# A change to a kernel

A Trainium2 kernel in Tile for eight cores. Each change is traced through the code before it is run; then its result is given, and at the end why.

## The inputs

From the reference program:

~~~python
D_MODEL = 1024
BATCH = 1
SEQ = 1024
DEPTH = 1
LRU_WIDTH = D_MODEL
LRU_HEADS = 16
LRU_BLOCK = LRU_WIDTH // LRU_HEADS
CONV_WIDTH = 4
CONV_LEFT = 2
RGLRU_C = 8.0
N_DIR = 2
N_HEADS = 16
N_KV_HEADS = 4
HEAD_DIM = 64
GROUP = N_HEADS // N_KV_HEADS
WINDOW = 128
BLOCK = 128
D_FF = ((8 * D_MODEL // 3 + 255) // 256) * 256
N_BRANCH = 2
Q_W = N_HEADS * HEAD_DIM
KV_W = N_KV_HEADS * HEAD_DIM
IN_W = 2 * LRU_WIDTH + Q_W + 2 * KV_W + N_BRANCH * D_MODEL
EPS = 1e-6
NEG_INF = -1e30
kernel_name = "hybrid_rglru_swa_gated_encoder"
_drawn_inputs = setup_float32
def setup_float32(seed: int = 0) -> dict:
    key = jax.random.key(0)
    ks = jax.random.split(key, 20)
    f32 = jnp.float32
    x = jax.random.normal(ks[0], (BATCH, SEQ, D_MODEL), f32)
    norm_mix_g = 1.0 + 0.05 * jax.random.normal(ks[1], (DEPTH, D_MODEL), f32)
    w_in = jax.random.normal(ks[2], (DEPTH, D_MODEL, IN_W), f32) * D_MODEL ** -0.5
    b_gate = 0.01 * jax.random.normal(ks[3], (DEPTH, N_BRANCH * D_MODEL), f32)
    conv_w = jax.random.normal(ks[4], (DEPTH, CONV_WIDTH, LRU_WIDTH), f32) * CONV_WIDTH ** -0.5
    conv_b = 0.01 * jax.random.normal(ks[5], (DEPTH, LRU_WIDTH), f32)
    u = jax.random.uniform(ks[6], (DEPTH, N_DIR, LRU_WIDTH), f32, minval=0.9, maxval=0.999)
    p = u ** (1.0 / RGLRU_C)
    lru_lambda = jnp.log(p) - jnp.log1p(-p)
    lru_wa = jax.random.normal(ks[7], (DEPTH, N_DIR, LRU_HEADS, LRU_BLOCK, LRU_BLOCK), f32) * LRU_BLOCK ** -0.5
    lru_ba = 0.01 * jax.random.normal(ks[8], (DEPTH, N_DIR, LRU_WIDTH), f32)
    lru_wx = jax.random.normal(ks[9], (DEPTH, N_DIR, LRU_HEADS, LRU_BLOCK, LRU_BLOCK), f32) * LRU_BLOCK ** -0.5
    lru_bx = 0.01 * jax.random.normal(ks[10], (DEPTH, N_DIR, LRU_WIDTH), f32)
    attn_sink = 0.5 * jax.random.normal(ks[11], (DEPTH, N_HEADS), f32)
    w_out = jax.random.normal(ks[12], (DEPTH, D_MODEL, D_MODEL), f32) * D_MODEL ** -0.5
    norm_ffn_g = 1.0 + 0.05 * jax.random.normal(ks[13], (DEPTH, D_MODEL), f32)
    w_ffn_in = jax.random.normal(ks[14], (DEPTH, D_MODEL, 2 * D_FF), f32) * D_MODEL ** -0.5
    w_ffn_out = jax.random.normal(ks[15], (DEPTH, D_FF, D_MODEL), f32) * D_FF ** -0.5
    norm_final_g = 1.0 + 0.05 * jax.random.normal(ks[16], (D_MODEL,), f32)
    return {"x": x, "norm_mix_g": norm_mix_g, "w_in": w_in, "b_gate": b_gate,
            "conv_w": conv_w, "conv_b": conv_b, "lru_lambda": lru_lambda,
            "lru_wa": lru_wa, "lru_ba": lru_ba, "lru_wx": lru_wx, "lru_bx": lru_bx,
            "attn_sink": attn_sink, "w_out": w_out, "norm_ffn_g": norm_ffn_g,
            "w_ffn_in": w_ffn_in, "w_ffn_out": w_ffn_out, "norm_final_g": norm_final_g}
def setup_float32(seed=0):
    import zlib
    import numpy as np
    out = dict(_drawn_inputs(seed))
    spreads = {}
    factors = {'b_gate': 40.222, 'lru_ba': 64.0, 'lru_bx': 50.899, 'attn_sink': 5.651}
    for name, (base, spread) in spreads.items():
        noise = np.random.default_rng([zlib.crc32(name.encode()), seed]).standard_normal(out[name].shape)
        drawn = base * np.exp(spread * noise) if base else spread * noise
        out[name] = __import__('jax').numpy.asarray(drawn.astype(out[name].dtype))
    for name, factor in factors.items():
        out[name] = (out[name] * factor).astype(out[name].dtype)
    return out
def setup_inputs():
    return {k: jnp.asarray(v).astype(jnp.bfloat16) for k, v in setup_float32(0).items()}
~~~

## The kernel

This version passes the check below.

~~~python
import numpy as np
import ml_dtypes
import concourse.bass as bass
import concourse.tile as tile
from concourse import mybir, dve_ops
F32 = mybir.dt.float32
BF = mybir.dt.bfloat16
ACT = mybir.ActivationFunctionType
ALU = mybir.AluOpType
ALL8 = ("core_a", "core_b", "hbm")
D = 1024
S = 1024
FF = 2816
EPS = 1e-6
GROUPS = [list(range(8))]
def input_shard_spec():
    return {
        "conv_w": (None, None, ALL8),
        "conv_b": (None, ALL8),
        "lru_lambda": (None, None, ALL8),
        "lru_wa": (None, None, ALL8, None, None),
        "lru_wx": (None, None, ALL8, None, None),
        "lru_ba": (None, None, ALL8),
        "lru_bx": (None, None, ALL8),
        "attn_sink": (None, ALL8),
    }
def _bias_table():
    q = np.arange(128)
    k = np.arange(384)
    dist = np.abs(q[:, None] + 128 - k[None, :]).astype(np.float64)
    slopes = np.exp2(-8.0 * (np.arange(16) + 1.0) / 16)
    out = -slopes[:, None, None] * dist[None]
    out = np.where(dist[None] <= 128, out, -1e30)
    return out.astype(np.float32).reshape(8, 2, 128, 384).transpose(0, 2, 1, 3).copy()
def kernel(tc: tile.TileContext, ins: dict, outs: list) -> None:
    nc = tc.nc
    out = outs[0]
    x = ins["x"]
    w_in = ins["w_in"]
    pid = nc.partition_id()
    ident_d = nc.inline_tensor(np.eye(128).astype(ml_dtypes.bfloat16), name="ident_tab")
    bias_d = nc.inline_tensor(_bias_table().reshape(1024, 768), name="bias_tab")
    def vcopy(o, i):
        nc.vector.tensor_copy(o, i)
    with (
        tc.tile_pool(name="wts", bufs=1) as wts,
        tc.tile_pool(name="const", bufs=1) as cst,
        tc.tile_pool(name="mm", bufs=4, space=bass.MemoryType.PSUM) as pmm,
        tc.tile_pool(name="pst", bufs=2, space=bass.MemoryType.PSUM) as pst,
        tc.tile_pool(name="psv", bufs=2, space=bass.MemoryType.PSUM) as psv,
    ):
        wfi_v = ins["w_ffn_in"][0].rearrange("(k p) c -> p k c", p=128)
        chunks = [(0, 512), (512, 512), (1024, 512), (1536, 512), (2048, 512), (2560, 256)]
        wfi = {}
        def wfi_load(pool, c):
            c0, n = chunks[c]
            loads = []
            for gu in range(2):
                t = pool.tile([128, 8, n], BF, name=f"wfi{c}_{gu}")
                loads.append(nc.sync.dma_start(out=t[:], in_=wfi_v[:, :, gu * FF + c0:gu * FF + c0 + n]))
                wfi[c, gu] = t
            return loads
        wout = wts.tile([128, 8, D], BF, name="wout")
        ident = cst.tile([128, 128], BF, name="ident")
        eps_t = cst.tile([128, 1], F32, name="eps_t")
        vec = cst.tile([128, 32], F32, name="vec")
        xown = cst.tile([128, D], BF, name="xown")
        gfin = cst.tile([128, D], BF, name="gfin")
        mrg = cst.tile([128, 8, 128], BF, name="mrg")
        mall = cst.tile([128, 8, 128], BF, name="mall")
        with (
            tc.tile_pool(name="p1", bufs=1) as p1,
            tc.manual_schedule(engines={mybir.EngineType.PE, mybir.EngineType.Activation}),
        ):
            xT = p1.tile([128, 8, S], BF, name="xT")
            wt = {n: p1.tile([128, 8, 128], BF, name="w" + n) for n in ("u", "g", "q", "kv", "z0", "z1")}
            bias = p1.tile([128, 2, 384], F32, name="bias")
            win_v = w_in[0].rearrange("(k p) c -> p k c", p=128)
            def wload(n, off, w=128, lo=0):
                nc.sync.dma_start(out=wt[n][:, :, lo:lo + w], in_=win_v[:, :, bass.ds(off, w)])
            rows = p1.tile([32, 128], BF, name="rows")
            nc.vector.memset(rows[:], 0.0)
            nc.vector.memset(eps_t[:], EPS)
            g = nc.gpsimd
            sc = nc.scalar
            sc.dma_start(out=ident[:], in_=ident_d[:, :])
            nc.scalar.preload_act_table_set("natural_log_exp_and_others")
            sc.dma_start(out=rows[0:8, :], in_=ins["norm_mix_g"][0].rearrange("(k p) -> k p", p=128))
            sc.dma_start(out=rows[21:23, :], in_=ins["lru_lambda"][0])
            sc.dma_start(out=rows[16:20, :], in_=ins["conv_w"][0])
            sc.dma_start(out=rows[20:21, :], in_=ins["conv_b"][:, :])
            g.dma_start(out=rows[23:25, :], in_=ins["lru_ba"][0])
            g.dma_start(out=rows[25:27, :], in_=ins["lru_bx"][0])
            g.dma_start(out=rows[27:29, :], in_=ins["b_gate"][0].rearrange("(b c) -> b c", b=2)[:, bass.ds(pid * 128, 128)])
            sc.dma_start(out=rows[8:16, :], in_=ins["norm_ffn_g"][0].rearrange("(k p) -> k p", p=128))
            xts = []
            def xload(t):
                xt = p1.tile([128, D], BF, name="xt", tag="xt", bufs=8)
                nc.sync.dma_start(out=xt[:], in_=x[0, t * 128:(t + 1) * 128, :])
                xts.append(xt)
            for t in range(6):
                xload(t)
            wload("u", pid * 128)
            xload(6)
            xload(7)
            gw = {}
            for d in range(2):
                for nm in ("a", "x"):
                    t = p1.tile([128, 128], BF, name=f"gw{nm}{d}")
                    nc.gpsimd.memset(t[:], 0.0)
                    for h in range(2):
                        g.dma_start(out=t[64 * h:64 * h + 64, 64 * h:64 * h + 64], in_=ins["lru_w" + nm][0, d, h])
                    gw[nm, d] = t
            sink = p1.tile([128, 2], BF, name="sink")
            g.dma_start(out=sink[:], in_=ins["attn_sink"][0].unsqueeze(0).to_broadcast([128, 2]))
            g.dma_start(out=gfin[:], in_=ins["norm_final_g"][:].unsqueeze(0).to_broadcast([128, D]))
            wload("g", pid * 128 + 1024)
            wload("q", pid * 128 + 2048)
            wload("kv", (pid // 2) * 64 + 3072, 64, 0)
            wload("kv", (pid // 2) * 64 + 3328, 64, 64)
            nc.sync.dma_start(out=bias[:].rearrange("p h k -> p (h k)"), in_=bias_d[bass.ds(pid * 128, 128), :])
            wload("z0", pid * 128 + 3584)
            wload("z1", pid * 128 + 4608)
            nc.sync.dma_start(out=xown[:], in_=x[0, bass.ds(pid * 128, 128), :])
            nc.sync.dma_start(out=wout[:], in_=ins["w_out"][0].rearrange("(k p) c -> p k c", p=128))
            for c in range(4):
                wfi_load(wts, c)
            pv_ = pst.tile([128, 32], BF, name="pvec", tag="pt")
            nc.tensor.transpose(pv_[:], rows[:], ident[0:32, 0:32])
            nc.vector.tensor_copy(vec[:], pv_[:])
            gmix = lambda k: vec[:, k:k + 1]
            hb = p1.tile([128, 6], F32, name="hb")
            sp = p1.tile([128, 8], F32, name="sp")
            c4 = p1.tile([128, 4], F32, name="c4")
            nsink = p1.tile([128, 2], F32, name="nsink")
            cdiag = [p1.tile([128, 128], BF, name=f"cd{k}") for k in range(4)]
            ss = p1.tile([128, 8], F32, name="ss")
            rstd = p1.tile([128, 8], F32, name="rstd")
            u = p1.tile([128, S + 8], BF, name="u")
            nc.vector.memset(u[:, 0:2], 0.0)
            nc.vector.memset(u[:, S + 2:S + 8], 0.0)
            def mmtile():
                return pmm.tile([128, 512], F32, name="ps", tag="mm")
            def proj(n, half):
                ps = mmtile()
                for k in range(8):
                    nc.tensor.matmul(ps[:], wt[n][:, k, :], xT[:, k, half * 512:half * 512 + 512],
                                     start=(k == 0), stop=(k == 7))
                return ps
            def u_proj(h):
                ps = proj("u", h)
                nc.scalar.activation(u[:, 2 + 512 * h:514 + 512 * h], ps[:], ACT.Copy)
            def stats(pr):
                ta = 2 * pr
                sq = p1.tile([128, D], BF, name="sq", tag="sq", bufs=2)
                nc.scalar.activation(sq[:], xts[ta][:], ACT.Square, accum_out=ss[:, ta:ta + 1])
                sq = p1.tile([128, D], BF, name="sq", tag="sq", bufs=2)
                nc.vector.custom_op(dve_ops.TENSOR_TENSOR_REDUCE, out=sq[:], in0=xts[ta + 1][:], in1=xts[ta + 1][:],
                                    s0=0.0, s1=1.0, accum_out=ss[:, ta + 1:ta + 2])
                rs = rstd[:, ta:ta + 2]
                nc.scalar.activation(rs, ss[:, ta:ta + 2], ACT.Ln, scale=1.0 / D, bias=eps_t[:])
                nc.scalar.activation(rs, rs, ACT.Exp, scale=-0.5)
                for t in (ta, ta + 1):
                    xs = p1.tile([128, D], BF, name="xs", tag="xs", bufs=4)
                    nc.vector.tensor_scalar_mul(xs[:], xts[t][:], rstd[:, t:t + 1])
                    xss.append(xs)
            xss = []
            xbanks = {}
            def x_transposes(t):
                if t % 4 == 0:
                    xbanks[t // 4] = [pmm.tile([128, 2, 512], BF, name="xps", tag="mm") for i in range(4)]
                tt = t % 4
                for k in range(8):
                    nc.tensor.transpose(xbanks[t // 4][k // 2][:, k % 2, tt * 128:tt * 128 + 128],
                                        xss[t][:, k * 128:k * 128 + 128], ident[:])
            def x_evac(half):
                for k in range(8):
                    dst = xT[:, k, half * 512:half * 512 + 512]
                    src = xbanks[half][k // 2][:, k % 2, :]
                    if k % 2 == 1:
                        nc.scalar.activation(dst, src, ACT.Copy, scale=gmix(k))
                    else:
                        nc.vector.tensor_scalar_mul(dst, src, gmix(k))
            stats(0)
            x_transposes(0)
            x_transposes(1)
            stats(1)
            x_transposes(2)
            x_transposes(3)
            stats(2)
            x_evac(0)
            stats(3)
            u_proj(0)
            for t in range(4, 8):
                x_transposes(t)
            x_evac(1)
            nc.scalar.activation(sp[:, 0:2], vec[:, 21:23], ACT.Abs)
            nc.scalar.activation(sp[:, 0:2], sp[:, 0:2], ACT.Exp, scale=-1.0)
            nc.scalar.activation(sp[:, 0:2], sp[:, 0:2], ACT.Ln, bias=1.0)
            nc.gpsimd.tensor_scalar(sp[:, 2:4], vec[:, 21:23], -1.0, 0.0, ALU.mult, ALU.max)
            nc.gpsimd.tensor_tensor(sp[:, 4:6], sp[:, 0:2], sp[:, 2:4], ALU.add)
            nc.gpsimd.tensor_scalar_mul(c4[:, 0:2], sp[:, 4:6], 4.0)
            nc.gpsimd.tensor_scalar_mul(c4[:, 2:4], sp[:, 4:6], -4.0)
            nc.gpsimd.tensor_scalar_mul(hb[:], vec[:, 23:29], 0.5)
            nc.gpsimd.tensor_scalar_mul(nsink[:], sink[:], -1.0)
            for k in range(4):
                nc.gpsimd.tensor_scalar_mul(cdiag[k][:], ident[:], vec[:, 16 + k:17 + k])
            u_proj(1)
            nc.scalar.preload_act_table_set("gelu_apprx_tanh_and_others")
            G = p1.tile([128, S], BF, name="G", tag="xt", bufs=8)
            t0 = p1.tile([128, S], BF, name="t0", tag="xt", bufs=8)
            t1 = p1.tile([128, S], BF, name="t1", tag="xt", bufs=8)
            uc = p1.tile([128, S], BF, name="uc")
            hsl = [slice(0, 512), slice(512, 1024)]
            def g_proj(h):
                ps = proj("g", h)
                nc.scalar.activation(G[:, hsl[h]], ps[:], ACT.Gelu_apprx_tanh)
            def conv(h):
                ps = mmtile()
                for k in range(4):
                    nc.tensor.matmul(ps[:], cdiag[k][:], u[:, 512 * h + k:512 * h + k + 512], start=(k == 0), stop=(k == 3))
                nc.scalar.activation(uc[:, hsl[h]], ps[:], ACT.Identity, bias=vec[:, 20:21])
            tr = [p1.tile([128, S], F32, name=f"tr{d}", tag="tr", bufs=2) for d in range(2)]
            iu = [p1.tile([128, S], BF, name=f"iu{d}") for d in range(2)]
            ti = [p1.tile([128, S], BF, name=f"ti{d}") for d in range(2)]
            a = [p1.tile([128, S], F32, name=f"a{d}") for d in range(2)]
            th = [p1.tile([128, S], F32, name=f"th{d}") for d in range(2)]
            def gate(d, h):
                sl = hsl[h]
                ps = mmtile()
                nc.tensor.matmul(ps[:], gw["a", d][:], uc[:, sl], start=True, stop=True)
                nc.scalar.activation(tr[d][:, sl], ps[:], ACT.Tanh, scale=0.5, bias=hb[:, d:d + 1])
                ps = mmtile()
                nc.tensor.matmul(ps[:], gw["x", d][:], uc[:, sl], start=True, stop=True)
                nc.scalar.activation(ti[d][:, sl], ps[:], ACT.Tanh, scale=0.5, bias=hb[:, 2 + d:3 + d])
                nc.vector.tensor_scalar_add(ti[d][:, sl], ti[d][:, sl], 1.0)
                nc.gpsimd.tensor_tensor(iu[d][:, sl], ti[d][:, sl], uc[:, sl], ALU.mult)
            conv(0)
            conv(1)
            q = p1.tile([128, S], BF, name="q", tag="xt", bufs=8)
            kk = p1.tile([128, S], BF, name="kk", tag="xt", bufs=8)
            vT = p1.tile([128, S], BF, name="vT", tag="xt", bufs=8)
            vn = p1.tile([128, 8, 64], BF, name="vn")
            def q_proj(h):
                ps = proj("q", h)
                nc.vector.tensor_scalar_mul(q[:, hsl[h]], ps[:], 0.125)
            def kv_proj(h):
                ps = proj("kv", h)
                nc.vector.tensor_copy(kk[0:64, hsl[h]], ps[0:64, :])
                nc.scalar.activation(kk[64:128, hsl[h]], ps[0:64, :], ACT.Copy)
                nc.scalar.activation(vT[64:128, hsl[h]], ps[64:128, :], ACT.Copy, scale=0.5)
            gate(0, 0)
            gate(0, 1)
            nc.scalar.activation(th[0][:], tr[0][:], ACT.Tanh, scale=c4[:, 0:1], bias=c4[:, 0:1])
            q_proj(0)
            gate(1, 0)
            gate(1, 1)
            nc.scalar.activation(th[1][:], tr[1][:], ACT.Tanh, scale=c4[:, 1:2], bias=c4[:, 1:2])
            kv_proj(0)
            g_proj(0)
            g_proj(1)
            nc.scalar.preload_act_table_set("exp_and_others")
            for d in range(2):
                a2 = p1.tile([128, S], F32, name=f"a2{d}", tag="tr", bufs=2)
                nc.scalar.activation(a[d][:], tr[d][:], ACT.Exp, scale=c4[:, 2 + d:3 + d], bias=c4[:, 2 + d:3 + d])
                for h in range(2):
                    nc.gpsimd.tensor_tensor(a2[:, hsl[h]], a[d][:, hsl[h]], a[d][:, hsl[h]], ALU.mult)
                    nc.vector.scalar_tensor_tensor(th[d][:, hsl[h]], a2[:, hsl[h]], 1.0, th[d][:, hsl[h]], ALU.add, ALU.mult)
                if d == 0:
                    q_proj(1)
                    kv_proj(1)
            pvt = pst.tile([128, 8, 64], BF, name="pvt", tag="pt")
            for t in range(8):
                nc.tensor.transpose(pvt[:, t, :], vT[64:128, t * 128:t * 128 + 128], ident[64:128, 64:128])
            nc.vector.tensor_copy(vn[:], pvt[:])
            sneg = [p1.tile([128, 385], F32, name=f"sneg{i}") for i in range(4)]
            for i in range(4):
                nc.gpsimd.tensor_copy(sneg[i][:, 384:385], nsink[:, i % 2:i % 2 + 1])
            nm = p1.tile([128, 16], F32, name="nm")
            den = p1.tile([128, 16], F32, name="den")
            rden = p1.tile([128, 16], F32, name="rden")
            pns, ptss, pos = {}, {}, {}
            def blk(b):
                lo, hi = (1 if b == 0 else 0), (2 if b == 7 else 3)
                return lo, hi, (hi - lo) * 128
            def s_part(b):
                lo, hi, n = blk(b)
                for hd in range(2):
                    j = b * 2 + hd
                    pr = slice(64 * hd, 64 * hd + 64)
                    psS = mmtile()
                    nc.tensor.matmul(psS[:, 0:n], q[pr, b * 128:b * 128 + 128],
                                     kk[pr, (b + lo - 1) * 128:(b + hi - 1) * 128], start=True, stop=True)
                    sn = sneg[(b % 2) * 2 + hd]
                    nc.vector.custom_op(dve_ops.TENSOR_TENSOR_REDUCE_ADD_MIN, out=sn[:, 384 - n:384], in0=psS[:, 0:n],
                                        in1=bias[:, hd, lo * 128:hi * 128], s0=nsink[:, hd:hd + 1], s1=-1.0,
                                        accum_out=nm[:, j:j + 1])
                    p = p1.tile([128, 385], BF, name="p", tag="p", bufs=3)
                    nc.scalar.activation(p[:, 384 - n:385], sn[:, 384 - n:385], ACT.Exp, scale=-1.0, bias=nm[:, j:j + 1],
                                         accum_out=den[:, j:j + 1])
                    nc.vector.reciprocal(rden[:, j:j + 1], den[:, j:j + 1])
                    pn = p1.tile([128, 384], BF, name="pn", tag="pn", bufs=4)
                    nc.vector.tensor_scalar_mul(pn[:, 384 - n:384], p[:, 384 - n:384], rden[:, j:j + 1])
                    pns[j] = pn
            def t_part(b):
                lo, hi, n = blk(b)
                ptp = pst.tile([128, 2, 3, 128], BF, name="ptp", tag="pt")
                pts = p1.tile([128, 2, 3, 128], BF, name="pts", tag="pts", bufs=2)
                nb = hi - lo
                for hd in range(2):
                    for c in range(nb):
                        o = 384 - n + c * 128
                        nc.tensor.transpose(ptp[:, hd, c, :], pns[2 * b + hd][:, o:o + 128], ident[:])
                nc.vector.tensor_copy(pts[:, :, 0:nb, :], ptp[:, :, 0:nb, :])
                ptss[b] = pts
            groups = [(0, 4), (4, 2), (6, 2)]
            yA = p1.tile([128, S], F32, name="yA", tag="tr", bufs=2)
            yb = [p1.tile([128, 512], F32, name="yb", tag="yb", bufs=2) for i in range(2)]
            def v_part(b):
                lo, hi, n = blk(b)
                nb = hi - lo
                gi = [i for i, (s, n_) in enumerate(groups) if s <= b < s + n_][0]
                g0, gn = groups[gi]
                if b == g0:
                    pos[gi] = psv.tile([128, 4, 128], F32, name="po", tag="pv")
                po = pos[gi]
                for hd in range(2):
                    for c in range(nb):
                        nc.tensor.matmul(po[64 * hd:64 * hd + 64, b - g0, :], vn[:, b + lo - 1 + c, :], ptss[b][:, hd, c, :],
                                         start=(c == 0), stop=(c == nb - 1))
                if b == g0 + gn - 1:
                    sl = slice(g0 * 128, (g0 + gn) * 128)
                    y = yb[gi % 2]
                    w = gn * 128
                    nc.vector.scalar_tensor_tensor(y[:, 0:w], t1[:, sl], 1.0, po[:, 0:gn, :].rearrange("p b t -> p (b t)"),
                                                   ALU.add, ALU.mult)
                    nc.vector.tensor_tensor(mrg[:, g0:g0 + gn, :].rearrange("p b t -> p (b t)"), y[:, 0:w], yA[:, sl], ALU.add)
            def z_proj(i, h):
                ps = proj(f"z{i}", h)
                nc.scalar.activation((t0, t1)[i][:, hsl[h]], ps[:], ACT.Tanh, scale=0.5, bias=hb[:, 4 + i:5 + i])
            s_part(0)
            s_part(1)
            z_proj(0, 0)
            t_part(0)
            s_part(2)
            v_part(0)
            z_proj(0, 1)
            t_part(1)
            nc.scalar.preload_act_table_set("sqrt_and_others")
            for d in range(2):
                nc.scalar.activation(th[d][:], th[d][:], ACT.Sqrt, scale=0.0625)
            nc.scalar.preload_act_table_set("exp_and_others")
            tg = G
            nc.vector.tensor_scalar_add(t0[:], t0[:], 1.0)
            nc.gpsimd.tensor_tensor(tg[:], t0[:], G[:], ALU.mult)
            for d in range(2):
                hh = th[d]
                nc.gpsimd.tensor_tensor(hh[:], hh[:], iu[d][:], ALU.mult)
                if d == 0:
                    nc.vector.tensor_tensor_scan(hh[:], a[d][:], hh[:], 0.0, ALU.mult, ALU.add)
                else:
                    nc.vector.tensor_tensor_scan(hh[:, ::-1], a[d][:, ::-1], hh[:, ::-1], 0.0, ALU.mult, ALU.add)
            for h in range(2):
                e = (nc.vector, nc.gpsimd)[h]
                e.tensor_tensor(yA[:, hsl[h]], th[0][:, hsl[h]], th[1][:, hsl[h]], ALU.add)
                e.tensor_tensor(yA[:, hsl[h]], yA[:, hsl[h]], tg[:, hsl[h]], ALU.mult)
            s_part(3)
            v_part(1)
            z_proj(1, 0)
            t_part(2)
            s_part(4)
            v_part(2)
            z_proj(1, 1)
            t_part(3)
            s_part(5)
            v_part(3)
            t_part(4)
            s_part(6)
            v_part(4)
            t_part(5)
            s_part(7)
            v_part(5)
            t_part(6)
            v_part(6)
            t_part(7)
            v_part(7)
        with tc.collective(replica_groups=GROUPS, shared_outs=[mall[:]], sems=1) as cc:
            (recv,) = cc.sems
            inc = cc.remote_dma_broadcast_einops(mall[:], mrg[:], remote_sem=recv, rearrange="R p S f -> S p R f")
            cc.wait_inc(recv, inc, acquire=[mall[:]])
        a2a = cc.last_trigger
        with tc.tile_pool(name="p2", bufs=1) as p2:
            wfo = p2.tile([128, 22, D], BF, name="wfo")
            wfo_v = ins["w_ffn_out"][0].rearrange("(k p) c -> p k c", p=128)
            def wfo_load(k0, k1):
                return [nc.sync.dma_start(out=wfo[:, k0:k1, :], in_=wfo_v[:, k0:k1, :])]
            lds = wfo_load(0, 4) + wfo_load(4, 8) + wfi_load(p2, 4) + wfo_load(8, 12) + wfi_load(p2, 5)
            lds += wfo_load(12, 16) + wfo_load(16, 22)
            for ld in lds:
                tc.add_manual_dep(ld.ins, a2a.ins.name, mybir.DependencyInfo(mybir.DependencyClass.Sync, mybir.DependencyReason.DATA))
            x2 = p2.tile([128, D], F32, name="x2")
            x2b = p2.tile([128, D], BF, name="x2b")
            x2T = p2.tile([128, 8, 128], BF, name="x2T")
            st = p2.tile([128, 8], F32, name="st")
            sq2 = p2.tile([128, D], BF, name="sq2")
            for h in range(2):
                sl = slice(512 * h, 512 * h + 512)
                ps = pmm.tile([128, 512], F32, name="ps", tag="mm")
                for r in range(8):
                    nc.tensor.matmul(ps[:], mall[:, r, :], wout[:, r, sl], start=(r == 0), stop=(r == 7))
                nc.vector.tensor_tensor(x2b[:, sl], ps[:], xown[:, sl], ALU.add)
                nc.vector.tensor_tensor(x2[:, sl], ps[:], xown[:, sl], ALU.add)
                pt2 = pst.tile([128, 4, 128], BF, name="pt2", tag="pt")
                for k in range(4):
                    nc.tensor.transpose(pt2[:, k, :], x2b[:, h * 512 + k * 128:h * 512 + k * 128 + 128], ident[:])
                for k in range(4):
                    nc.vector.tensor_scalar_mul(x2T[:, 4 * h + k, :], pt2[:, k, :], vec[:, 8 + 4 * h + k:9 + 4 * h + k])
            nc.scalar.activation(sq2[:], x2[:], ACT.Square, accum_out=st[:, 0:1])
            nc.scalar.activation(st[:, 1:2], st[:, 0:1], ACT.Sqrt, scale=1.0 / D, bias=eps_t[:])
            nc.vector.reciprocal(st[:, 2:3], st[:, 1:2])
            r2 = st[:, 2:3]
            hT = p2.tile([128, 22, 128], BF, name="hT")
            po2 = [psv.tile([128, 512], F32, name=f"po2{h}", tag="pv") for h in range(2)]
            def ffn_out(c0, n):
                for f in range(c0 // 128, (c0 + n) // 128):
                    for h in range(2):
                        nc.tensor.matmul(po2[h][:], hT[:, f, :], wfo[:, f, 512 * h:512 * h + 512],
                                         start=(f == 0), stop=(f == 21))
            prev = None
            for c, (c0, n) in enumerate(chunks):
                pg = pmm.tile([128, 512], F32, name="pg", tag="mm")
                for k in range(8):
                    nc.tensor.matmul(pg[:, 0:n], x2T[:, k, :], wfi[c, 0][:, k, :], start=(k == 0), stop=(k == 7))
                sg = p2.tile([128, 512], F32, name="sg", tag="sg", bufs=2)
                nc.scalar.activation(sg[:, 0:n], pg[:, 0:n], ACT.Silu, scale=r2)
                pu = pmm.tile([128, 512], F32, name="pu", tag="mm")
                for k in range(8):
                    nc.tensor.matmul(pu[:, 0:n], x2T[:, k, :], wfi[c, 1][:, k, :], start=(k == 0), stop=(k == 7))
                hb_ = p2.tile([128, 512], BF, name="hb_", tag="hb_", bufs=2)
                nc.vector.scalar_tensor_tensor(hb_[:, 0:n], pu[:, 0:n], r2, sg[:, 0:n], ALU.mult, ALU.mult)
                pt2 = pst.tile([128, 4, 128], BF, name="pt2", tag="pt")
                m = n // 128
                for k in range(m):
                    nc.tensor.transpose(pt2[:, k, :], hb_[:, k * 128:k * 128 + 128], ident[:])
                nc.vector.tensor_copy(hT[:, c0 // 128:c0 // 128 + m, :], pt2[:, 0:m, :])
                ffn_out(c0, n)
            x3 = p2.tile([128, D], F32, name="x3")
            for h in range(2):
                sl = slice(512 * h, 512 * h + 512)
                nc.vector.tensor_tensor(x3[:, sl], po2[h][:], x2[:, sl], ALU.add)
                nc.scalar.activation(sq2[:, sl], x3[:, sl], ACT.Square, accum_out=st[:, 3 + h:4 + h])
            nc.vector.tensor_tensor(st[:, 5:6], st[:, 3:4], st[:, 4:5], ALU.add)
            nc.scalar.activation(st[:, 6:7], st[:, 5:6], ACT.Sqrt, scale=1.0 / D, bias=eps_t[:])
            nc.vector.reciprocal(st[:, 7:8], st[:, 6:7])
            ob = p2.tile([128, D], BF, name="ob")
            nc.vector.scalar_tensor_tensor(ob[:], x3[:], st[:, 7:8], gfin[:], ALU.mult, ALU.mult)
            oall = p2.tile([128, 8, D], BF, name="oall")
            with tc.collective(replica_groups=GROUPS, shared_outs=[oall[:]], sems=1) as cc:
                (recv,) = cc.sems
                inc = cc.remote_dma_broadcast_einops(oall[:], ob[:], remote_sem=recv, repeat="R p f -> S p R f")
                cc.wait_inc(recv, inc, acquire=[oall[:]])
            ov = out[0].rearrange("(r p) c -> p r c", p=128)
            nc.sync.dma_start(out=ov[:, 0:4, :], in_=oall[:, 0:4, :])
            nc.scalar.dma_start(out=ov[:, 4:8, :], in_=oall[:, 4:8, :])
~~~

## The check

Each version is built for the chip and then run in the instruction-level simulator with its race detector on. The run must end, and the outputs must be finite and agree with the reference within bounds. A version can fail by a data race, a semaphore race, a deadlock, NaN or inf, wrong values, a read of memory that it has not written, or a refusal by the build. The simulator fills memory that was never written with NaN and refuses most reads of bytes that still belong to an earlier tile. Tile gives a tile its slot at its first write; tiles of one tag take their slots in the order in which the code first writes them, while other ready work may be reordered; a deadlock over slots is found when the kernel is built. The race detector takes semaphore waits and drains, with what follows from them, as order. Queue order serves between TensorE's matmuls and transposes, except in the row-tile case below; on another engine it does not order a compute instruction's write after an earlier compute instruction's read, whatever the distance. It also counts as data races, when nothing orders them, two engines on one PSUM bank and 32-partition quadrant, reads included; two matmuls from different row tiles of one tiling mode into one bank and quadrant; and two Pool instructions in which different Q7 cores both read or both write the same 16 partitions, the cores being counted from each operand's start partition. A wait on an engine's compute instruction covers its earlier compute instructions. Most reads of SBUF or PSUM bytes last written under another tensor's name are refused, padding included.

## Change 1, to the kernel above

~~~diff
--- before.py
+++ after.py
@@ -82,27 +82,38 @@
             nc.vector.memset(rows[:], 0.0)
             nc.vector.memset(eps_t[:], EPS)
             g = nc.gpsimd
-            sc = nc.scalar
-            sc.dma_start(out=ident[:], in_=ident_d[:, :])
+            sy = nc.sync
             nc.scalar.preload_act_table_set("natural_log_exp_and_others")
-            sc.dma_start(out=rows[0:8, :], in_=ins["norm_mix_g"][0].rearrange("(k p) -> k p", p=128))
-            sc.dma_start(out=rows[21:23, :], in_=ins["lru_lambda"][0])
-            sc.dma_start(out=rows[16:20, :], in_=ins["conv_w"][0])
-            sc.dma_start(out=rows[20:21, :], in_=ins["conv_b"][:, :])
-            g.dma_start(out=rows[23:25, :], in_=ins["lru_ba"][0])
-            g.dma_start(out=rows[25:27, :], in_=ins["lru_bx"][0])
-            g.dma_start(out=rows[27:29, :], in_=ins["b_gate"][0].rearrange("(b c) -> b c", b=2)[:, bass.ds(pid * 128, 128)])
-            sc.dma_start(out=rows[8:16, :], in_=ins["norm_ffn_g"][0].rearrange("(k p) -> k p", p=128))
             xts = []
             def xload(t):
                 xt = p1.tile([128, D], BF, name="xt", tag="xt", bufs=8)
                 nc.sync.dma_start(out=xt[:], in_=x[0, t * 128:(t + 1) * 128, :])
                 xts.append(xt)
-            for t in range(6):
-                xload(t)
-            wload("u", pid * 128)
+            g.dma_start(out=rows[16:20, :], in_=ins["conv_w"][0])
+            g.dma_start(out=rows[20:21, :], in_=ins["conv_b"][:, :])
+            g.dma_start(out=rows[23:25, :], in_=ins["lru_ba"][0])
+            g.dma_start(out=rows[25:27, :], in_=ins["lru_bx"][0])
+            g.dma_start(out=rows[27:29, :], in_=ins["b_gate"][0].rearrange("(b c) -> b c", b=2)[:, bass.ds(pid * 128, 128)])
+            xload(0)
+            sy.dma_start(out=ident[:], in_=ident_d[:, :])
+            xload(1)
+            xload(2)
+            xload(3)
+            sy.dma_start(out=rows[0:8, :], in_=ins["norm_mix_g"][0].rearrange("(k p) -> k p", p=128))
+            xload(4)
+            sy.dma_start(out=rows[8:16, :], in_=ins["norm_ffn_g"][0].rearrange("(k p) -> k p", p=128))
+            xload(5)
+            sy.dma_start(out=rows[21:23, :], in_=ins["lru_lambda"][0])
             xload(6)
             xload(7)
+            wload("u", pid * 128)
+            wload("q", pid * 128 + 2048)
+            wload("kv", (pid // 2) * 64 + 3072, 64, 0)
+            wload("kv", (pid // 2) * 64 + 3328, 64, 64)
+            nc.sync.dma_start(out=bias[:].rearrange("p h k -> p (h k)"), in_=bias_d[bass.ds(pid * 128, 128), :])
+            wload("z0", pid * 128 + 3584)
+            wload("z1", pid * 128 + 4608)
+            wload("g", pid * 128 + 1024)
             gw = {}
             for d in range(2):
                 for nm in ("a", "x"):
@@ -114,13 +125,6 @@
             sink = p1.tile([128, 2], BF, name="sink")
             g.dma_start(out=sink[:], in_=ins["attn_sink"][0].unsqueeze(0).to_broadcast([128, 2]))
             g.dma_start(out=gfin[:], in_=ins["norm_final_g"][:].unsqueeze(0).to_broadcast([128, D]))
-            wload("g", pid * 128 + 1024)
-            wload("q", pid * 128 + 2048)
-            wload("kv", (pid // 2) * 64 + 3072, 64, 0)
-            wload("kv", (pid // 2) * 64 + 3328, 64, 64)
-            nc.sync.dma_start(out=bias[:].rearrange("p h k -> p (h k)"), in_=bias_d[bass.ds(pid * 128, 128), :])
-            wload("z0", pid * 128 + 3584)
-            wload("z1", pid * 128 + 4608)
             nc.sync.dma_start(out=xown[:], in_=x[0, bass.ds(pid * 128, 128), :])
             nc.sync.dma_start(out=wout[:], in_=ins["w_out"][0].rearrange("(k p) c -> p k c", p=128))
             for c in range(4):
@@ -141,15 +145,33 @@
             nc.vector.memset(u[:, S + 2:S + 8], 0.0)
             def mmtile():
                 return pmm.tile([128, 512], F32, name="ps", tag="mm")
-            def proj(n, half):
-                ps = mmtile()
+            def proj(n, half, pool=pmm, tag="mm"):
+                ps = pool.tile([128, 512], F32, name="ps", tag=tag)
                 for k in range(8):
                     nc.tensor.matmul(ps[:], wt[n][:, k, :], xT[:, k, half * 512:half * 512 + 512],
                                      start=(k == 0), stop=(k == 7))
                 return ps
-            def u_proj(h):
-                ps = proj("u", h)
+            def u_proj(h, *a):
+                ps = proj("u", h, *a)
                 nc.scalar.activation(u[:, 2 + 512 * h:514 + 512 * h], ps[:], ACT.Copy)
+            q = p1.tile([128, S], BF, name="q")
+            kk = p1.tile([128, S], BF, name="kk")
+            vT = p1.tile([128, S], BF, name="vT")
+            vn = p1.tile([128, 8, 64], BF, name="vn")
+            hsl = [slice(0, 512), slice(512, 1024)]
+            def q_proj(h, *a):
+                ps = proj("q", h, *a)
+                nc.vector.tensor_scalar_mul(q[:, hsl[h]], ps[:], 0.125)
+            def kv_proj(h, *a):
+                ps = proj("kv", h, *a)
+                nc.vector.tensor_copy(kk[0:64, hsl[h]], ps[0:64, :])
+                nc.vector.tensor_copy(kk[64:128, hsl[h]], ps[0:64, :])
+                nc.vector.tensor_scalar_mul(vT[64:128, hsl[h]], ps[64:128, :], 0.5)
+            def vn_part(h):
+                pvt = pst.tile([128, 4, 64], BF, name="pvt", tag="pt")
+                for t in range(4):
+                    nc.tensor.transpose(pvt[:, t, :], vT[64:128, (4 * h + t) * 128:(4 * h + t + 1) * 128], ident[64:128, 64:128])
+                nc.vector.tensor_copy(vn[:, 4 * h:4 * h + 4, :], pvt[:])
             def stats(pr):
                 ta = 2 * pr
                 sq = p1.tile([128, D], BF, name="sq", tag="sq", bufs=2)
@@ -189,11 +211,6 @@
             x_transposes(3)
             stats(2)
             x_evac(0)
-            stats(3)
-            u_proj(0)
-            for t in range(4, 8):
-                x_transposes(t)
-            x_evac(1)
             nc.scalar.activation(sp[:, 0:2], vec[:, 21:23], ACT.Abs)
             nc.scalar.activation(sp[:, 0:2], sp[:, 0:2], ACT.Exp, scale=-1.0)
             nc.scalar.activation(sp[:, 0:2], sp[:, 0:2], ACT.Ln, bias=1.0)
@@ -205,13 +222,19 @@
             nc.gpsimd.tensor_scalar_mul(nsink[:], sink[:], -1.0)
             for k in range(4):
                 nc.gpsimd.tensor_scalar_mul(cdiag[k][:], ident[:], vec[:, 16 + k:17 + k])
+            stats(3)
+            u_proj(0, pst, "pt")
+            q_proj(0, psv, "pv")
+            for t in range(4, 8):
+                x_transposes(t)
+            x_evac(1)
+            kv_proj(0, psv, "pv")
             u_proj(1)
-            nc.scalar.preload_act_table_set("gelu_apprx_tanh_and_others")
+            nc.scalar.preload_act_table_set("exp_and_others")
             G = p1.tile([128, S], BF, name="G", tag="xt", bufs=8)
             t0 = p1.tile([128, S], BF, name="t0", tag="xt", bufs=8)
             t1 = p1.tile([128, S], BF, name="t1", tag="xt", bufs=8)
             uc = p1.tile([128, S], BF, name="uc")
-            hsl = [slice(0, 512), slice(512, 1024)]
             def g_proj(h):
                 ps = proj("g", h)
                 nc.scalar.activation(G[:, hsl[h]], ps[:], ACT.Gelu_apprx_tanh)
@@ -219,10 +242,10 @@
                 ps = mmtile()
                 for k in range(4):
                     nc.tensor.matmul(ps[:], cdiag[k][:], u[:, 512 * h + k:512 * h + k + 512], start=(k == 0), stop=(k == 3))
-                nc.scalar.activation(uc[:, hsl[h]], ps[:], ACT.Identity, bias=vec[:, 20:21])
+                nc.vector.tensor_scalar_add(uc[:, hsl[h]], ps[:], vec[:, 20:21])
             tr = [p1.tile([128, S], F32, name=f"tr{d}", tag="tr", bufs=2) for d in range(2)]
-            iu = [p1.tile([128, S], BF, name=f"iu{d}") for d in range(2)]
-            ti = [p1.tile([128, S], BF, name=f"ti{d}") for d in range(2)]
+            iu = [p1.tile([128, S], BF, name=f"iu{d}", tag="xt", bufs=8) for d in range(2)]
+            ti = [p1.tile([128, S], BF, name=f"ti{d}", tag="xt", bufs=8) for d in range(2)]
             a = [p1.tile([128, S], F32, name=f"a{d}") for d in range(2)]
             th = [p1.tile([128, S], F32, name=f"th{d}") for d in range(2)]
             def gate(d, h):
@@ -237,42 +260,14 @@
                 nc.gpsimd.tensor_tensor(iu[d][:, sl], ti[d][:, sl], uc[:, sl], ALU.mult)
             conv(0)
             conv(1)
-            q = p1.tile([128, S], BF, name="q", tag="xt", bufs=8)
-            kk = p1.tile([128, S], BF, name="kk", tag="xt", bufs=8)
-            vT = p1.tile([128, S], BF, name="vT", tag="xt", bufs=8)
-            vn = p1.tile([128, 8, 64], BF, name="vn")
-            def q_proj(h):
-                ps = proj("q", h)
-                nc.vector.tensor_scalar_mul(q[:, hsl[h]], ps[:], 0.125)
-            def kv_proj(h):
-                ps = proj("kv", h)
-                nc.vector.tensor_copy(kk[0:64, hsl[h]], ps[0:64, :])
-                nc.scalar.activation(kk[64:128, hsl[h]], ps[0:64, :], ACT.Copy)
-                nc.scalar.activation(vT[64:128, hsl[h]], ps[64:128, :], ACT.Copy, scale=0.5)
-            gate(0, 0)
-            gate(0, 1)
-            nc.scalar.activation(th[0][:], tr[0][:], ACT.Tanh, scale=c4[:, 0:1], bias=c4[:, 0:1])
-            q_proj(0)
-            gate(1, 0)
-            gate(1, 1)
-            nc.scalar.activation(th[1][:], tr[1][:], ACT.Tanh, scale=c4[:, 1:2], bias=c4[:, 1:2])
-            kv_proj(0)
-            g_proj(0)
-            g_proj(1)
-            nc.scalar.preload_act_table_set("exp_and_others")
-            for d in range(2):
+            def th_part(d):
+                nc.scalar.activation(th[d][:], tr[d][:], ACT.Tanh, scale=c4[:, d:d + 1], bias=c4[:, d:d + 1])
+            def a_part(d):
                 a2 = p1.tile([128, S], F32, name=f"a2{d}", tag="tr", bufs=2)
                 nc.scalar.activation(a[d][:], tr[d][:], ACT.Exp, scale=c4[:, 2 + d:3 + d], bias=c4[:, 2 + d:3 + d])
                 for h in range(2):
                     nc.gpsimd.tensor_tensor(a2[:, hsl[h]], a[d][:, hsl[h]], a[d][:, hsl[h]], ALU.mult)
                     nc.vector.scalar_tensor_tensor(th[d][:, hsl[h]], a2[:, hsl[h]], 1.0, th[d][:, hsl[h]], ALU.add, ALU.mult)
-                if d == 0:
-                    q_proj(1)
-                    kv_proj(1)
-            pvt = pst.tile([128, 8, 64], BF, name="pvt", tag="pt")
-            for t in range(8):
-                nc.tensor.transpose(pvt[:, t, :], vT[64:128, t * 128:t * 128 + 128], ident[64:128, 64:128])
-            nc.vector.tensor_copy(vn[:], pvt[:])
             sneg = [p1.tile([128, 385], F32, name=f"sneg{i}") for i in range(4)]
             for i in range(4):
                 nc.gpsimd.tensor_copy(sneg[i][:, 384:385], nsink[:, i % 2:i % 2 + 1])
@@ -338,45 +333,65 @@
             def z_proj(i, h):
                 ps = proj(f"z{i}", h)
                 nc.scalar.activation((t0, t1)[i][:, hsl[h]], ps[:], ACT.Tanh, scale=0.5, bias=hb[:, 4 + i:5 + i])
+            def sqrt_part():
+                for d in range(2):
+                    nc.scalar.activation(th[d][:], th[d][:], ACT.Sqrt, scale=0.0625)
+                    hh = th[d]
+                    nc.gpsimd.tensor_tensor(hh[:], hh[:], iu[d][:], ALU.mult)
+                    if d == 0:
+                        nc.vector.tensor_tensor_scan(hh[:], a[d][:], hh[:], 0.0, ALU.mult, ALU.add)
+                    else:
+                        nc.vector.tensor_tensor_scan(hh[:, ::-1], a[d][:, ::-1], hh[:, ::-1], 0.0, ALU.mult, ALU.add)
+            def tg_part(h):
+                nc.vector.tensor_scalar_add(t0[:, hsl[h]], t0[:, hsl[h]], 1.0)
+                nc.gpsimd.tensor_tensor(G[:, hsl[h]], t0[:, hsl[h]], G[:, hsl[h]], ALU.mult)
+            def yA_part(h):
+                e = (nc.vector, nc.gpsimd)[h]
+                e.tensor_tensor(yA[:, hsl[h]], th[0][:, hsl[h]], th[1][:, hsl[h]], ALU.add)
+                e.tensor_tensor(yA[:, hsl[h]], yA[:, hsl[h]], G[:, hsl[h]], ALU.mult)
+            gate(0, 0)
+            gate(0, 1)
+            th_part(0)
+            vn_part(0)
             s_part(0)
+            gate(1, 0)
+            gate(1, 1)
+            th_part(1)
+            q_proj(1)
+            a_part(0)
             s_part(1)
-            z_proj(0, 0)
+            kv_proj(1)
             t_part(0)
+            a_part(1)
+            vn_part(1)
             s_part(2)
             v_part(0)
-            z_proj(0, 1)
             t_part(1)
-            nc.scalar.preload_act_table_set("sqrt_and_others")
-            for d in range(2):
-                nc.scalar.activation(th[d][:], th[d][:], ACT.Sqrt, scale=0.0625)
-            nc.scalar.preload_act_table_set("exp_and_others")
-            tg = G
-            nc.vector.tensor_scalar_add(t0[:], t0[:], 1.0)
-            nc.gpsimd.tensor_tensor(tg[:], t0[:], G[:], ALU.mult)
-            for d in range(2):
-                hh = th[d]
-                nc.gpsimd.tensor_tensor(hh[:], hh[:], iu[d][:], ALU.mult)
-                if d == 0:
-                    nc.vector.tensor_tensor_scan(hh[:], a[d][:], hh[:], 0.0, ALU.mult, ALU.add)
-                else:
-                    nc.vector.tensor_tensor_scan(hh[:, ::-1], a[d][:, ::-1], hh[:, ::-1], 0.0, ALU.mult, ALU.add)
-            for h in range(2):
-                e = (nc.vector, nc.gpsimd)[h]
-                e.tensor_tensor(yA[:, hsl[h]], th[0][:, hsl[h]], th[1][:, hsl[h]], ALU.add)
-                e.tensor_tensor(yA[:, hsl[h]], yA[:, hsl[h]], tg[:, hsl[h]], ALU.mult)
+            z_proj(0, 0)
             s_part(3)
             v_part(1)
+            t_part(2)
+            nc.scalar.preload_act_table_set("gelu_apprx_tanh_and_others")
+            g_proj(0)
+            g_proj(1)
+            nc.scalar.preload_act_table_set("sqrt_and_others")
+            sqrt_part()
+            nc.scalar.preload_act_table_set("exp_and_others")
+            v_part(2)
+            s_part(4)
             z_proj(1, 0)
-            t_part(2)
-            s_part(4)
-            v_part(2)
-            z_proj(1, 1)
             t_part(3)
+            tg_part(0)
             s_part(5)
             v_part(3)
+            z_proj(0, 1)
             t_part(4)
+            tg_part(1)
+            yA_part(0)
+            yA_part(1)
             s_part(6)
             v_part(4)
+            z_proj(1, 1)
             t_part(5)
             s_part(7)
             v_part(5)
~~~

### Trace

1. The diff, hunk by hunk.
 - DMA hunks: `rows`, `ident` and `xt` loads are reordered, and those that were on the ACT queue move to the sync and Pool queues. The `wload` order changes.
 - Projection hunk: `proj` takes a pool and tag. `q`, `kk` and `vT` become plain p1 tiles instead of tag "xt". The `kk` and `vT` copies move to Vector, and `vn` is filled in two halves by `vn_part`.
 - Stats hunk: the softplus block moves ahead of `stats(3)`. `u_proj(0)` uses tag "pt"; `q_proj(0)` and `kv_proj(0)` use tag "pv".
 - Gate hunk: `iu` and `ti` join tag "xt", the conv evacuation moves to Vector, and `th_part` and `a_part` are defined.
 - Last hunk: `sqrt_part`, `tg_part` and `yA_part` are defined, and the call sequence of attention, gates and merge is rewritten.

2. Loads: is every row of `rows` still written before `nc.tensor.transpose(pv_[:], rows[:], ...)`? Rows 0:8, 8:16, 16:20, 20, 21:23, 23:25, 25:27 and 27:29 each keep one DMA, and 29:32 come from the memset. `ident` is loaded on sync. All precede the transpose in the code, and Tile tracks those dependencies. Nothing is lost. The list `xts` is still filled in order 0 to 7.

3. Softplus moved up: it reads `vec`, `sink` and `ident`, all loaded or written earlier, and writes `sp`, `c4`, `hb`, `nsink` and `cdiag`. Their first readers outside the block (conv, gates, `th_part`, the `sneg` copies) come later. `vec` is written by the `tensor_copy` from `pv_`. No read here precedes its write.

4. PSUM: mm has 4 banks, pst 2, psv 2, which is 8 in total. A `ps` of [128, 512] F32 is 2 KiB, one bank, so it fits "pt" and "pv" alike. On "pv" the order is q half 0, kv half 0, then `po` of groups 0, 1 and 2. The first two are freed by their Vector copies before any `po` is needed. On "mm", `x_transposes(4)` takes four banks after `x_evac(0)` has emptied the previous four. No cycle.

5. The new Vector operands: `tensor_copy(kk[64:128, ...], ps[0:64, :])` has one PSUM input starting at partition 0 and an SBUF output starting at 64, one tensor input only. `tensor_scalar_mul(vT[64:128], ps[64:128], 0.5)` and `tensor_scalar_add(uc, ps, vec[:, 20:21])` also have a single PSUM tensor, and the scalar in `vec` is F32. The Trainium skill's PSUM page limits a VectorE instruction to one tensor input from PSUM, pointer scalars not counted. These respect it.

6. Tag "xt": eight x tiles, then first writes in code order `ti0`, `iu0`, `ti1`, `iu1`, `t0`, `G`, `t1`. That is seven followers for eight slots, and each replaces an x tile whose last reader is in `stats`, all written before conv. No follower waits on another. Space: `q`, `kk`, `vT` add 3 x 2048 bytes, while `iu` and `ti` remove 4 x 2048, so the total falls by 2 KiB.

7. Attention operands. `s_part(0)` reads `q` columns 0:128 and `kk` 0:256, from half 0. `s_part(3)` reads `kk` 256:640, after `kv_proj(1)`. `s_part(7)` reads 768:1024. `v_part(2)` reads `vn` 1 to 3, from `vn_part(0)`. `v_part(3)` reads `vn` 2 to 4, after `vn_part(1)`. All are present.

8. Rotations of `pn` (4) and `pts` (2). `s_part(2)` needs the `pn` of block 0, released by `t_part(0)`, which stands earlier. `s_part(4)` follows `t_part(2)`. `t_part(2)` needs the `pts` of block 0, read by `v_part(0)`, earlier. `t_part(3)` follows `v_part(1)`. The PE stream can advance.

9. Tag "tr", 2 slots: `tr0`, `tr1`, `a20`, `a21`, then `yA`. `a20` replaces `tr0`, whose last readers are `th_part(0)` and the Exp in `a_part(0)`, ahead of the first `a2` write. `a21` replaces `tr1` likewise. `yA` should replace `a20`, whose last reader is the `scalar_tensor_tensor` in `a_part(0)`. The slots alone are sound if `yA` is written before it is used.

10. Who writes `yA`, and when? Its only writer is `yA_part`, by `e.tensor_tensor(yA[:, hsl[h]], th[0]..., th[1]..., ALU.add)`. In the old code that block ran straight after the scans, before `s_part(3)`, so before every group end. In the new sequence the calls run `s_part(5)`, `v_part(3)`, `z_proj(0, 1)`, `t_part(4)`, `tg_part(1)`, `yA_part(0)`, `yA_part(1)`.

11. What does `v_part(3)` read? `groups = [(0, 4), (4, 2), (6, 2)]` lies between two hunks whose line offsets agree (338 against 333, the -5 already accumulated), so it is unchanged. For b = 3, gi = 0, g0 = 0, gn = 4, and `b == g0 + gn - 1` is true. It forms `y` from `t1[:, 0:512]`, which `z_proj(1, 0)` wrote, and then runs `nc.vector.tensor_tensor(mrg[:, 0:4, :]..., y[:, 0:512], yA[:, 0:512], ALU.add)`. No instruction earlier in the code writes any byte of `yA`.

12. Can reordering save it? Dependencies follow the traced order. The read precedes the write, so the later Vector write in `yA_part(0)` becomes a write after this read and is held behind it. The read has no producer to wait for. Its bytes belong to tag "tr", where `a20` or `a21` last wrote, under another name.

13. The remaining group ends: `v_part(5)` reads `yA` 512:768 and `t1` 512:768, after `yA_part(1)` and `z_proj(1, 1)`. `v_part(7)` reads 768:1024. Both are fine. `tg_part(0)` follows `g_proj` and `z_proj(0, 0)`; `tg_part(1)` follows `z_proj(0, 1)`. In the rewritten call sequence Tanh, Exp, Gelu and Sqrt each run under a preload of a fitting set.

14. Weighing: the single fault is certain on every schedule, the merge of blocks 0 to 3 consuming `yA` before `yA_part(0)`. The likely form is a refused read of bytes never written under that name. A complaint or slot cycle from the builder, whose treatment of a tile read before its first write is not printed, is the lesser alternative; NaN is less likely still, since those bytes held `a2` data.

Verdict before the run: it reads memory that it has not written, or goes out of bounds (chance of passing: 3 in 100).

### Result

The version read memory that it had not written, or went out of bounds.

~~~text
concourse.bass_interp.WorkerFailure: Worker process crashed during simulation: 1 (exit code 1), 2 (exit code 1), 3 (exit code 1), 4 (exit code 1), 5 (exit code 1), 6 (exit code 1), 7 (exit code 1), 8 (exit code 1)
Worker 1 raised RuntimeError: Attempt to read data for sbuf tensor yA_452 (id: 96) accessed memory that's potentially conflicting with
- tr1_420 (line 246, id: 80)
(The other workers' errors are in this exception's `raised`, and on stderr.)
~~~

## Trying a fix

Steps 10 to 12 found it: the refused tensor yA_452 is the `yA` that `v_part(3)` reads before `yA_part(0)`. The bytes carry tr1_420 (line 246), so `yA` lies in the slot of `tr1`, whereas step 12 named `a20` or `a21`. The first half must precede `v_part(3)`.

~~~diff
--- before.py
+++ after.py
@@ -383,4 +383,5 @@
             t_part(3)
             tg_part(0)
+            yA_part(0)
             s_part(5)
             v_part(3)
@@ -388,5 +389,4 @@
             t_part(4)
             tg_part(1)
-            yA_part(0)
             yA_part(1)
             s_part(6)
~~~

`yA_part(0)` now follows `sqrt_part()` and `tg_part(0)`, its inputs, and writes columns 0:512 before `v_part(3)` reads them. `yA_part(1)` still stands before `v_part(5)`. No tile is added, and the first writes of tag "tr" keep their order. The moved lines run on Vector, so the ordered PE and Activation streams are unchanged. A race or wrong value that the refused read hid is the remaining risk, and a small one. Chance of passing: 88 in 100.

The patched version passed the check.

The run confirms that the order of `yA_part(0)` and `v_part(3)` was the only fault the check meets; it does not show which slots the tiles took, and the patched version was not run on a chip. The patch cures the fault with the first half alone. It gives up part of the late placement: `yA_part(0)` now stands ahead of `s_part(5)`, which does not need it; between `s_part(5)` and `v_part(3)` would also do in the code.

## Why change 1 failed

The rule is the check's: most reads of bytes last written under another tensor's name are refused, and this Vector read is one of them. Dependencies follow the traced order, so a write called later is held behind the read and cannot feed it. In the passing kernel the same lines were safe because the `yA` block stood ahead of `s_part(3)`, before every group end.

A chip would be harmed, as the code alone shows: blocks 0 to 3 would add leftover bytes instead of the recurrence output (not run).

The trace in hindsight. The verdict was right, and one side claim about the slots does not fit the message. Steps 10 to 12 decided it. The result settles the doubt in step 14: the build accepted the read before first write, and the simulator refused it. The side claim is in step 12, "`a20` or `a21` last wrote", and step 14 repeats it, while the message names `tr1` alone. The code does write `a21` before this read, since `t1` comes from `z_proj(1, 0)`, behind the Sqrt on the manually scheduled ACT queue. So the message speaks against step 9 too, where `a21` replaces `tr1` and `yA` should replace `a20`. A tile takes a free slot of its tag, so `a21` can have taken the slot that `a20` left, with the bytes of `tr1` still in the other; the slots themselves are not printed, so this is inferred. Both answers give another tile's bytes, and the patched version passes with the order of the calls as its sole change.

To carry over. When a block is wrapped in a helper and called later in a hand-ordered sequence, find every reader of its output, including one hidden in a conditional tail such as the group end in `v_part`, and check that the writer's call precedes it.
